# A change to a kernel

A Trainium2 kernel in Tile for eight cores. Each change is traced through the code before it is run; then its result is given, and at the end why.

## The inputs

From the reference program:

~~~python
D_MODEL = 1024
BATCH = 1
SEQ = 256
DEPTH = 2
CTX_LEN = 256
GRID_W = 64
N_HEADS = 8
Q_LORA = 384
KV_LORA = 256
QK_NOPE = 64
QK_ROPE = 32
V_DIM = 64
QK_DIM = QK_NOPE + QK_ROPE
ROPE_BASE = 10000.0
Q_BLOCK = 128
F_GROUPS = 4
F_GROUP_W = 128
F_WIDTH = F_GROUPS * F_GROUP_W
RNN_WIDTH = 512
RNN_HEADS = 8
RNN_BLOCK = RNN_WIDTH // RNN_HEADS
RNN_CONV = 4
LRU_C = 8.0
D_FF = 2816
FFN_CONV = 3
N_BRANCH = 3
N_MOD = 6
EPS = 1e-6
IN_SIZES = (Q_LORA, KV_LORA, QK_ROPE, F_WIDTH, RNN_WIDTH, RNN_WIDTH, N_BRANCH * D_MODEL)
D_IN = Q_LORA + KV_LORA + QK_ROPE + F_WIDTH + 2 * RNN_WIDTH + N_BRANCH * D_MODEL
kernel_name = 'hybrid_mla_fnet_rglru_prefix_dit'
~~~

The reference program's inputs, by name, type and shape, before any split over the cores:

~~~text
x: bfloat16 [1, 256, 1024]
c: bfloat16 [1, 1024]
ctx: bfloat16 [1, 256, 1024]
c_ctx: bfloat16 [1024]
w_ada: bfloat16 [2, 1024, 6144]
b_ada: bfloat16 [2, 6144]
norm_mix: bfloat16 [2, 1024]
norm_ffn: bfloat16 [2, 1024]
w_in: bfloat16 [2, 1024, 5280]
q_norm: bfloat16 [2, 384]
kv_norm: bfloat16 [2, 256]
w_uq: bfloat16 [2, 384, 8, 96]
w_ukv: bfloat16 [2, 256, 8, 128]
w_o_attn: bfloat16 [2, 512, 1024]
w_o_fourier: bfloat16 [2, 512, 1024]
rnn_conv_w: bfloat16 [2, 4, 512]
rnn_conv_b: bfloat16 [2, 512]
rg_w_a: bfloat16 [2, 2, 8, 64, 64]
rg_b_a: bfloat16 [2, 2, 512]
rg_w_x: bfloat16 [2, 2, 8, 64, 64]
rg_b_x: bfloat16 [2, 2, 512]
rg_lambda: bfloat16 [2, 2, 512]
w_o_rnn: bfloat16 [2, 512, 1024]
w_out: bfloat16 [2, 1024, 1024]
w_up: bfloat16 [2, 1024, 5632]
ffn_conv_w: bfloat16 [2, 3, 5632]
ffn_conv_b: bfloat16 [2, 5632]
w_down: bfloat16 [2, 2816, 1024]
final_norm: bfloat16 [1024]
~~~

## The kernel

This version passes the check below. Parts that the changes do not touch are left out, as marked.

~~~python
from contextlib import ExitStack
import numpy as np
import ml_dtypes
import concourse.bass as bass
import concourse.tile as tile
from concourse import mybir
AF = mybir.ActivationFunctionType
ALU = mybir.AluOpType
AX = mybir.AxisListType
F32 = mybir.dt.float32
BF = mybir.dt.bfloat16
I32 = mybir.dt.int32
HF = mybir.dt.float16
GROUPS = [list(range(8))]
ALL = ("core_a", "core_b", "hbm")
T = 256
EPS = 1e-6
MT = (128, 128, 96)
def input_shard_spec():
    return {
        "c": (None, ALL), "c_ctx": (ALL,), "w_ada": (None, ALL, None),
# ... lines 22 to 26 left out
        "norm_ffn": (None, ALL), "rnn_conv_w": (None, None, ALL), "rnn_conv_b": (None, ALL),
        "rg_b_a": (None, None, ALL), "rg_b_x": (None, None, ALL), "rg_lambda": (None, None, ALL),
        "final_norm": (ALL,),
    }
VROWS = {}
_n = 0
for _k, _c in (("mix", 1), ("ffn", 1), ("bada", 6), ("qn", 3), ("kvn", 2), ("cw", 4), ("cb", 1), ("ba", 1), ("bx", 1),
               ("lam", 1)):
    VROWS[_k] = (_n, _c)
    _n += 2 * _c
VFIN = _n
NV = _n + 1
def _tables():
    w = np.arange(128)
    ang = 2 * np.pi * np.outer(w, w) / 128
    cs = np.zeros((2, 128, 128), np.float64)
    for h in range(2):
        cs[h, :, :64] = np.cos(ang[:, 64 * h:64 * h + 64]) / np.sqrt(128)
        cs[h, :, 64:] = np.sin(ang[:, 64 * h:64 * h + 64]) / np.sqrt(128)
# ... lines 46 to 51 left out
    rc = np.zeros((128, T)); rc[:64] = 1; rc[64:80] = np.cos(a); rc[80:96] = np.cos(a)
# ... lines 53 to 58 left out
    st = np.zeros((128, 64)); st[np.arange(64), np.arange(64)] = 1; st[64 + np.arange(64), np.arange(64)] = 1
    tab = np.concatenate([np.eye(128), selk, rot, st, rc, rs, dl], 1)
    return tab.astype(np.float16), cs.astype(np.float16)
TAB_ID, TAB_SELK, TAB_ROT, TAB_ST, TAB_RC, TAB_RS, TAB_DL = 0, 128, 224, 256, 320, 576, 832
def kernel(tc, ins, outs):
    with ExitStack() as ctx:
        _Kernel(tc, ins, outs, ctx).run()
class _Kernel:
    def __init__(self, tc, ins, outs, ctx):
        self.tc, self.nc, self.ins, self.out = tc, tc.nc, ins, outs[0]
# ... lines 69 to 76 stand in the diff
    def const(self, name, shape, dt=BF):
        return self.cp.tile(shape, dt, name=name)
    SHARED = {"prx": "mf", "pd": "lg", "sq": "ub", "zg": "lg", "xt0": "gyf", "xt1": "gyr", "xsq": "lg", "fo0": "gyf", "fo1": "gyr"}
    def act(self, name, s, shape, dt=HF):
        self.nuid += 1
        return self.ap.tile(shape, dt, name=f"{name}{s}_{self.nuid}", tag=f"{self.SHARED.get(name, name)}{s}")
    def tmp(self, name, shape, dt=HF):
        return self.wk.tile(shape, dt, name=name, tag=name)
    def ps(self, shape, dt=F32, pool=None):
        self.nuid += 1
        pool = pool or self.pm
        tag = "mm" if pool is self.pm else "at"
# ... lines 89 to 93 left out
    def exchange(self, sends, stream):
        with self.tc.collective(replica_groups=GROUPS, shared_outs=[d for d, *_ in sends], sems=len(sends), stream=stream) as cc:
            for i, (d, src, kind, pat, sizes) in enumerate(sends):
                inc = cc.remote_dma_broadcast_einops(d, src, remote_sem=cc.sems[i], sizes=sizes, **{kind: pat})
                cc.wait_inc(cc.sems[i], inc, acquire=[d])
    def load(self, name, shape, src, dt=BF, tag=None, throttle=False):
        t = self.cp.tile(shape, dt, name=name, tag=tag or name)
        self.dma(t[:], src, throttle)
        return t
    def dma(self, out, src, throttle=True):
# ... lines 104 to 127 stand in the diff
        nc.scalar.dma_start(out=self.tab[:, 0:128], in_=tsrc[:, 0:128])
        self.badaD = self.const("badaD", [128, 12, 8])
        bsrc = ins["b_ada"].rearrange("l (i p t) -> p (l i) t", p=128, t=8)
        nc.scalar.dma_start(out=self.badaD[:, 0:2, :], in_=bsrc[:, 0:2, :])
        self.nmixD = self.const("nmixD", [128, 8])
        nc.scalar.dma_start(out=self.nmixD[:], in_=ins["norm_mix"][0].rearrange("(p t) -> p t", t=8))
        pid = self.pid = nc.sync.partition_id()
        self.half = nc.sync.snap(pid % 2)
        self.grp = nc.sync.snap(pid // 2)
# ... lines 137 to 156 stand in the diff
        self.load_ada(1, 1)
        self.load_win(1, (0, 2, 1))
        self.load_small(1)
        self.load_win(1, (3, 4, 5))
        self.load_big(1, "o")
        self.load_big(1, "up")
    def load_ada(self, l, h):
        wa = self.ins["w_ada"]
        n = 4 if h else 2
        t = self.wada[l][h] = self.cp.tile([128, 1024 * n], BF, name=f"wada{l}{h}", tag="wadaB" if h else "wadaA")
        for j in range(0, n, 2):
            self.dma(t[:, 1024 * j:1024 * j + 2048], wa[l, :, 2048 * h + 1024 * j:2048 * h + 1024 * j + 2048])
    def load_win(self, l, which):
        nc, pid = self.nc, self.pid
        w = self.ins["w_in"][l].rearrange("(p t) c -> p t c", t=8)
        t = self.win.setdefault(l, {})
# ... lines 173 to 211 stand in the diff
        self.wukv[l] = self.load(f"wukv{l}", [128, 2, 128], ins["w_ukv"][l].rearrange("(t p) h e -> p t (h e)", p=128), throttle=th)
    def load_big(self, l, part):
        ins, pid = self.ins, self.pid
        if l == 0 and part == "o":
            self.wo, self.wout, self.wup, self.wdn = {}, {}, {}, {}
        if part == "o":
            self.wo[l] = [self.load(f"wo{l}{i}", [128, 4, 128], ins[k][l].rearrange("(p q) c -> p q c", q=4), throttle=True)
                          for i, k in enumerate(("w_o_attn", "w_o_fourier", "w_o_rnn"))]
            self.wout[l] = self.load(f"wout{l}", [128, 8, 128], ins["w_out"][l].rearrange("(p t) c -> p t c", t=8), throttle=True)
        else:
            up = ins["w_up"][l].rearrange("(p t) c -> p t c", t=8)
            self.wup[l] = [self.const(f"wup{l}{h}", [128, 8, 352]) for h in range(2)]
            for h in (1, 0):
                for t in (0, 4):
                    self.dma(self.wup[l][h][:, t:t + 4, :], up[:, t:t + 4, bass.ds(pid * 352 + 2816 * h, 352)])
    def load_down(self, l):
        ins = self.ins
        self.wdn[l] = self.cp.tile([128, 3, 1024], BF, name=f"wdn{l}", tag="wadaB" if l else "wdn0")
        self.dma(self.wdn[l][:, 0:2, :], ins["w_down"][l, 0:256, :].rearrange("(t p) c -> p t c", p=128))
        self.dma(self.wdn[l][0:96, 2, :], ins["w_down"][l, 256:352, :])
    def consts(self):
        nc = self.nc
        self.ident = self.tab[:, TAB_ID:TAB_ID + 128]
        self.ones = self.const("ones", [128, 128])
        nc.vector.memset(self.ones[:], 1.0)
        self.onesh = self.const("onesh", [128, 128], HF)
        nc.vector.memset(self.onesh[:], 1.0)
        self.tiny = self.const("tinyc", [128, 1], F32)
        nc.vector.memset(self.tiny[:], 0.0)
    def rsqrt(self, parts, n, tag):
        nc = self.nc
        x = self.tmp(f"{tag}x", [128, n], F32)
# ... lines 244 to 255 stand in the diff
        for i in range(2):
            self.nc.vector.tensor_scalar(out=d[:, i, :], in0=self.ident, scalar1=cols[:, i:i + 1], scalar2=None, op0=ALU.mult)
        return d
    def vec(self, key, l, i=0, p0=0, p1=128):
        b, n = VROWS[key]
        k = b + l * n + i
        return self.vcol[p0:p1, k:k + 1]
    def prep_vecs(self):
        nc = self.nc
        ps = self.ps([128, 128])
        nc.tensor.matmul(ps[:], self.vrow[:], self.ident, start=True, stop=True)
        self.vcol = self.const("vcol", [128, 128], F32)
        nc.vector.tensor_copy(self.vcol[:], ps[:])
        pf = self.ps([128, 6, 8])
        for m in range(6):
# ... lines 271 to 279 stand in the diff
        t2 = self.const("sp2", [128, 2], F32)
        nc.vector.tensor_scalar(out=t1[:], in0=lam, scalar1=-1.0, scalar2=None, op0=ALU.mult)
        nc.vector.tensor_tensor(out=t2[:], in0=lam, in1=t1[:], op=ALU.min)
        nc.scalar.activation(t2[:], t2[:], AF.Exp)
        nc.scalar.activation(t2[:], t2[:], AF.Ln, bias=1.0)
        nc.vector.tensor_scalar(out=t1[:], in0=t1[:], scalar1=0.0, scalar2=None, op0=ALU.max)
        nc.vector.tensor_tensor(out=t2[:], in0=t1[:], in1=t2[:], op=ALU.add)
# ... lines 287 to 290 left out
        b, _ = VROWS["ba"]
        self.hb = self.const("hb", [128, 4], F32)
        nc.vector.tensor_scalar(out=self.hb[:], in0=self.vcol[:, b:b + 4], scalar1=0.5, scalar2=None, op0=ALU.mult)
    def prep_layer(self, l):
# ... lines 295 to 298 left out
        for k in range(4):
            for h in range(2):
                nc.vector.tensor_scalar(out=d[:, k, h, :], in0=self.ident[0:64, 0:64], scalar1=self.vec("cw", l, k, 0, 64),
                                        scalar2=None, op0=ALU.mult)
        self.dconv[l] = d
        wq = self.const(f"wqf{l}", [128, 3, 96], HF)
        for t in range(3):
            nc.vector.tensor_scalar(out=wq[:, t, :], in0=self.wuq[l][:, t, :], scalar1=self.vec("qn", l, t),
                                    scalar2=None, op0=ALU.mult)
        r = self.wrot[l] = self.const(f"wrot{l}", [128, 3, 32], HF)
        nc.vector.tensor_scalar(out=r[:, :, 0:16], in0=wq[:, :, 80:96], scalar1=-1.0, scalar2=None, op0=ALU.mult)
        nc.vector.tensor_copy(r[:, :, 16:32], wq[:, :, 64:80])
        wk = self.const(f"wk{l}", [128, 2, 128], HF)
        for t in range(2):
            nc.vector.tensor_scalar(out=wk[:, t, :], in0=self.wukv[l][:, t, :], scalar1=self.vec("kvn", l, t), scalar2=None, op0=ALU.mult)
        self.wk_ = getattr(self, "wk_", {})
        self.wk_[l] = wk
# ... lines 316 to 328 stand in the diff
        t = self.const("csil_t", [128, 2], F32)
        nc.scalar.activation(t[:], self.csb[:], AF.Tanh, scale=0.5)
        nc.vector.scalar_tensor_tensor(out=t[:], in0=t[:], scalar=1.0, in1=self.csb[:], op0=ALU.add, op1=ALU.mult)
        self.csil = self.const("csil", [128, 2], HF)
        nc.vector.tensor_scalar(out=self.csil[:], in0=t[:], scalar1=0.5, scalar2=None, op0=ALU.mult)
        self.modD, self.modO = {}, {}
    def wada_cols(self, l, i, sl):
# ... lines 336 to 338 left out
    def ada(self, l, chD, chO, name):
# ... lines 340 to 342 left out
        if chD:
            n = len(chD)
            pD = self.ps([128, n * 16])
            for a, i in enumerate(chD):
                for t in range(8):
                    c = (a * 8 + t) * 2
                    nc.tensor.matmul(pD[:, c:c + 2], self.wada_cols(l, i, slice(t, 1024, 8)), self.csil[:], start=True, stop=True)
# ... lines 350 to 352 left out
            sends.append((gD[:], sD[:], "repeat", "R p f -> S p R f", None))
        if chO:
            m = len(chO)
            pO = self.ps([128, 8, m * 2])
            for a, i in enumerate(chO):
                for g in range(8):
                    nc.tensor.matmul(pO[:, g, 2 * a:2 * a + 2], self.wada_cols(l, i, slice(128 * g, 128 * g + 128)), self.csil[:],
# ... lines 360 to 363 left out
            sends.append((gO[:], sO[:], "rearrange", "R p S f -> S p R f", None))
        self.exchange(sends, "ada")
        if chD:
            r = self.const(f"rD{name}", [128, n * 16], F32)
            nc.vector.tensor_reduce(out=r[:], in_=gD[:].rearrange("p r f -> p f r"), axis=AX.X, op=ALU.add)
            for a, i in enumerate(chD):
                mD = self.const(f"mD{l}{i}", [128, 8, 2], F32)
                for s in range(2):
                    nc.vector.tensor_tensor(out=mD[:, :, s], in0=r[:, a * 16:a * 16 + 16].rearrange("p (t s) -> p t s", s=2)[:, :, s],
                                            in1=self.badaD[:, 6 * l + i, :], op=ALU.add)
                self.modD[l, i] = mD
        if chO:
            r = self.const(f"rO{name}", [128, m * 2], F32)
            nc.vector.tensor_reduce(out=r[:], in_=gO[:].rearrange("p r f -> p f r"), axis=AX.X, op=ALU.add)
            for a, i in enumerate(chO):
                mO = self.const(f"mO{l}{i}", [128, 2], F32)
                nc.vector.tensor_scalar(out=mO[:], in0=r[:, 2 * a:2 * a + 2], scalar1=self.vec("bada", l, i), scalar2=None, op0=ALU.add)
# ... lines 381 to 385 left out
        for i, key in ((1, "mix"), (4, "ffn")):
            if i in chO:
                g = self.const(f"gs{l}{i}", [128, 2], F32)
                nc.vector.tensor_scalar(out=g[:], in0=self.modO[l, i][:], scalar1=1.0, scalar2=self.vec(key, l), op0=ALU.add, op1=ALU.mult)
                self.modO[l, i] = g
    def bias_rows(self, l, which):
        nc = self.nc
        sh = self.const(f"sh{l}{which}", [128, 8, 2], HF)
        i = 0 if which == "mix" else 3
        nc.vector.tensor_copy(sh[:], self.modD[l, i][:])
        ps = self.ps([128, 6, 2])
        b = self.const(f"bias{l}{which}", [128, 6, 2], F32)
        for m in range(6):
            if which == "mix":
                n, w = 128, lambda t: self.win[l][m][:, t, :]
            else:
# ... lines 402 to 409 stand in the diff
            self.bmixh = hb
        else:
            nb = self.const(f"nb{l}", [128, 6, 2], HF)
# ... lines 413 to 424 stand in the diff
        nc = self.nc
# ... lines 426 to 432 stand in the diff
        nc = self.nc
        po = self.ps([128, 2, 128])
        for i in range(2):
            nc.tensor.matmul(po[:, i, :], self.xo[:, 2 * s + i, :], self.ident, start=True, stop=True)
        xr = self.act("xres", s, [128, T], F32)
        nc.vector.tensor_copy(xr[:], po[:].rearrange("p i t -> p (i t)"))
        self.st[s]["xr"] = xr
    def mod0(self, s):
        nc = self.nc
        if s == 0:
            self.gsD = self.const("gsD", [128, 8, 2], F32)
            for k in range(2):
                nc.vector.scalar_tensor_tensor(out=self.gsD[:, :, k], in0=self.modD[0, 1][:, :, k], scalar=1.0, in1=self.nmixD[:],
                                               op0=ALU.add, op1=ALU.mult)
        h = self.act("zf", s, [128, 8, T])
        dx = self.st[s]["dx"]
        for t2 in range(4):
            pt = self.ps([128, 2, T])
            for k in range(2):
                for i in range(2):
                    nc.tensor.matmul(pt[:, k, 128 * i:128 * i + 128], self.xt[s, i][:, 2 * t2 + k::8], dx[:, i, :], start=True, stop=True)
            for k in range(2):
                t = 2 * t2 + k
                if k:
                    nc.scalar.activation(h[:, t, :], pt[:, k, :], AF.Identity, scale=self.gsD[:, t, s:s + 1], bias=self.modD[0, 0][:, t, s:s + 1])
                else:
                    nc.vector.tensor_scalar(out=h[:, t, :], in0=pt[:, k, :], scalar1=self.gsD[:, t, s:s + 1],
                                            scalar2=self.modD[0, 0][:, t, s:s + 1], op0=ALU.mult, op1=ALU.add)
        self.st[s]["zf"] = h
    def proj(self, l, s, m, n=128):
        ps = self.ps([128, T])
# ... lines 464 to 467 left out
        r = self.tmp("rsp", [128, T], F32)
        self.nc.vector.tensor_tensor(out=r[0:n, :], in0=ps[0:n, :], in1=self.st[s]["rs"][0:n, :], op=ALU.mult)
        return r
    def with_bias(self, l, s, m, out, src, p0=0, p1=128):
        if l == 0:
            self.nc.scalar.copy(out, src)
        else:
            self.nc.scalar.activation(out, src, AF.Identity, bias=self.bmix[p0:p1, m, s:s + 1])
    def latents(self, l, s):
        src = self.proj(l, s, 0)
        lat = self.act("lat", s, [128, T])
        self.with_bias(l, s, 0, lat[:], src[:])
        lg = self.act("lg", s, [128, 8, T])
        self.exchange([(lg[:], lat[:], "repeat", "R p f -> S p R f", None)], f"s{s}")
        self.st[s]["lg"] = lg
    def fourier(self, l, s):
        nc = self.nc
        src = self.proj(l, s, 1)
        uf = self.act("uf", s, [128, T])
        self.with_bias(l, s, 1, uf[:], src[:])
        pz = self.ps([128, 2, 128], pool=self.pa)
        for i in range(2):
            nc.tensor.matmul(pz[:, i, :], uf[:, 128 * i:128 * i + 128], self.cs[:], start=True, stop=True)
        z = self.act("fz", s, [128, 2, 128])
        nc.vector.tensor_copy(z[:], pz[:])
        py = self.ps([64, T], pool=self.pa)
        self.mms(py[:], [(z[:, i, 64 * k:64 * k + 64], self.tab[:, TAB_DL + (2 * i + k) * T:TAB_DL + (2 * i + k + 1) * T])
                         for i in range(2) for k in range(2)])
        yf = self.act("yf", s, [64, T])
        nc.scalar.copy(yf[:], py[:])
        self.st[s]["yf"] = yf
    def rnn(self, l, s, full=True):
        nc = self.nc
        st = self.st[s]
        src = self.proj(l, s, 2, 128 if full else 64)
        u2 = self.act("u2", s, [64, T + 3])
# ... lines 504 to 515 stand in the diff
        nc.vector.tensor_scalar(out=u[:], in0=pc[:], scalar1=self.vec("cb", l), scalar2=None, op0=ALU.add)
        pr = self.ps([128, T], pool=self.pa)
        nc.tensor.matmul(pr[:], self.wga[l][:].rearrange("p d j -> p (d j)"), u[0:64, :], start=True, stop=True)
        px = self.ps([128, T], pool=self.pa)
        nc.tensor.matmul(px[:], self.wgx[l][:].rearrange("p d j -> p (d j)"), u[0:64, :], start=True, stop=True)
        tr = self.act("tr", s, [128, T], F32)
        nc.scalar.activation(tr[:], pr[:], AF.Tanh, scale=0.5, bias=self.hb[:, l:l + 1])
        ti = self.tmp("ti", [128, T])
        nc.scalar.activation(ti[:], px[:], AF.Tanh, scale=0.5, bias=self.hb[:, 2 + l:3 + l])
        th = self.act("th", s, [128, T], F32)
        nc.scalar.activation(th[:], tr[:], AF.Tanh, scale=self.hcn[:, l:l + 1], bias=self.hcn[:, l:l + 1])
# ... lines 527 to 534 stand in the diff
        a = self.act("ra", s, [128, T], F32)
        nc.scalar.activation(a[:], st["tr"][:], AF.Exp, scale=self.hc[:, l:l + 1], bias=self.hc[:, l:l + 1])
        v = self.act("rv", s, [128, T], F32)
        nc.gpsimd.tensor_tensor(out=v[:], in0=a[:], in1=a[:], op=ALU.mult)
        nc.vector.scalar_tensor_tensor(out=v[:], in0=v[:], scalar=1.0, in1=st["th"][:], op0=ALU.add, op1=ALU.mult)
        st.update(a=a, v=v)
    def rnn_sqrt(self, s):
        v = self.st[s]["v"]
        self.nc.scalar.activation(v[:], v[:], AF.Sqrt, scale=0.25, bias=self.tiny[:])
    def rnn_scan(self, l, s, full=True):
        nc = self.nc
        st = self.st[s]
# ... lines 547 to 553 left out
        nc.vector.tensor_tensor_scan(out=h[0:64, :], data0=a[0:64, :], data1=bt[0:64, :], initial=i0, op0=ALU.mult, op1=ALU.add)
        nc.vector.tensor_tensor_scan(out=h[64:128, ::-1], data0=a[64:128, ::-1], data1=bt[64:128, ::-1], initial=i1,
                                     op0=ALU.mult, op1=ALU.add)
# ... lines 557 to 560 left out
        if full:
            ph = self.ps([64, T], pool=self.pa)
            nc.tensor.matmul(ph[:], self.tab[:, TAB_ST:TAB_ST + 64], h[:], start=True, stop=True)
            yr = self.act("yr", s, [64, T])
            nc.vector.tensor_tensor(out=yr[:], in0=ph[:], in1=st["gu"][64:128, :], op=ALU.mult)
            st["yr"] = yr
    def gates(self, l, s):
        nc = self.nc
        g = self.act("gt", s, [128, 3, T])
        for i in range(3):
            src = self.proj(l, s, 3 + i)
            if l == 0:
                nc.scalar.activation(g[:, i, :], src[:], AF.Tanh, scale=0.5)
            else:
                nc.scalar.activation(g[:, i, :], src[:], AF.Tanh, scale=0.5, bias=self.bmixh[:, i, s:s + 1])
        self.st[s]["gt"] = g
    def qkv(self, l, s, with_q=True):
        nc = self.nc
        st = self.st[s]
        lg = st["lg"]
        if s == 0:
# ... lines 582 to 591 stand in the diff
                pqr = self.ps([96, T], pool=self.pa)
                self.mms(pqr[64:96, :], [(self.wrot[l][:, t, :], lg[:, t, :]) for t in range(3)])
# ... lines 594 to 608 stand in the diff
        pb = self.ps([64, T], pool=self.pa)
        for i in range(2):
            nc.tensor.matmul(pb[:, 128 * i:128 * i + 128], self.onesh[:, 0:64], dk[:, i, :], start=True, stop=True)
        rb = self.tmp("rkb", [64, T], F32)
        nc.scalar.copy(rb[:], pb[:])
        if with_q:
            q = self.act("q", s, [96, T])
            if s == 0:
                nc.vector.tensor_copy(q[:], pq[:])
            else:
                nc.vector.tensor_tensor(out=q[:], in0=pq[:], in1=self.tab[0:96, TAB_RC:TAB_RC + T], op=ALU.mult)
                rt = self.tmp("rt", [96, T])
# ... lines 621 to 627 stand in the diff
        nc.vector.tensor_tensor(out=K[0:64, :], in0=pk[:], in1=rb[:], op=ALU.mult)
        if s == 0:
            nc.vector.tensor_copy(K[64:96, :], lg[0:32, 5, :])
        else:
            pkr = self.ps([96, T], pool=self.pa)
            nc.tensor.matmul(pkr[64:96, :], self.tab[0:32, TAB_ROT:TAB_ROT + 32], lg[0:32, 5, :], start=True, stop=True)
            rt = self.tmp("rt", [96, T])
            nc.vector.tensor_tensor(out=rt[64:96, :], in0=pkr[64:96, :], in1=rs_t, op=ALU.mult)
            r2 = self.tmp("rt2", [96, T])
            nc.vector.tensor_tensor(out=r2[64:96, :], in0=lg[0:32, 5, :], in1=rc_t, op=ALU.mult)
            nc.vector.tensor_tensor(out=K[64:96, :], in0=r2[64:96, :], in1=rt[64:96, :], op=ALU.add)
        pv = self.ps([128, 2, 64], pool=self.pa)
        for i in range(2):
            self.mms(pv[:, i, :], [(lg[:, 3 + t, 128 * i:128 * i + 128], self.wk_[l][:, t, 64:128]) for t in range(2)])
        for i in range(2):
            nc.scalar.activation(self.V[:, 2 * s + i, :], pv[:, i, :], AF.Copy, scale=rkv[:, i:i + 1])
    def attend(self, l, s):
        nc = self.nc
        st = self.st[s]
        nk = 4 if s else 2
        pyt = self.ps([64, T], pool=self.pa)
        for i in range(2):
            p = self.ps([128, nk * 128], pool=self.pa)
            nc.tensor.matmul(p[:], st["q"][:, 128 * i:128 * i + 128], self.K[:, 0:nk * 128], start=True, stop=True)
            mx = self.tmp("mx", [128, 1], F32)
            nc.vector.reduce_max(mx[:], p[:], axis=AX.X)
            nc.vector.tensor_scalar(out=mx[:], in0=mx[:], scalar1=-1.0, scalar2=st["qsc"][:, i:i + 1], op0=ALU.mult, op1=ALU.mult)
            pr = self.tmp("pr", [128, nk * 128])
            sm = self.tmp("sm", [128, 1], F32)
            nc.scalar.activation(pr[:], p[:], AF.Exp, scale=st["qsc"][:, i:i + 1], bias=mx[:], accum_out=sm[:])
            nc.vector.reciprocal(sm[:], sm[:])
            dg = self.tmp("dg", [128, 128])
            nc.vector.tensor_scalar(out=dg[:], in0=self.ident, scalar1=sm[:], scalar2=None, op0=ALU.mult)
            pt = self.ps([128, nk, 128], pool=self.pa)
# ... lines 662 to 668 stand in the diff
        st["ya"] = ya
    def send_y(self, l, s):
        st = self.st[s]
        sends = []
        st["yg"] = {}
        for i, k in ((1, "yf"), (2, "yr"), (0, "ya")):
            g = self.act(f"g{k}", s, [128, 4, T])
            sends.append((g[:], st[k][:], "repeat", "R (p q) f -> S (R p) q f", {"p": 16, "q": 4}))
            st["yg"][i] = g
        self.exchange(sends, f"s{s}")
    def merge(self, l, s):
        nc = self.nc
        st = self.st[s]
        g = st["gt"]
        parts = []
        for i in (1, 2, 0):
            ps = self.ps([128, T])
            self.mms(ps[:], [(self.wo[l][i][:, q, :], st["yg"][i][:, q, :]) for q in range(4)])
            m = self.tmp(f"mg{i}", [128, T])
            nc.vector.scalar_tensor_tensor(out=m[:], in0=g[:, i, :], scalar=1.0, in1=ps[:], op0=ALU.add, op1=ALU.mult)
            parts.append(m)
        m = self.act("mgd", s, [128, T])
        nc.vector.tensor_tensor(out=parts[0][:], in0=parts[0][:], in1=parts[1][:], op=ALU.add)
        nc.vector.tensor_tensor(out=m[:], in0=parts[0][:], in1=parts[2][:], op=ALU.add)
        mf = self.act("mf", s, [128, 8, T])
        self.exchange([(mf[:], m[:], "repeat", "R (p t) f -> S (R p) t f", {"p": 16, "t": 8})], f"s{s}")
        ps = self.ps([128, T])
        self.mms(ps[:], [(self.wout[l][:, t, :], mf[:, t, :]) for t in range(8)])
        self.residual(l, s, ps, self.modO[l, 2])
    def residual(self, l, s, ps, gate):
        xr = self.st[s]["xr"]
        self.nc.vector.scalar_tensor_tensor(out=xr[:], in0=ps[:], scalar=gate[:, s:s + 1], in1=xr[:], op0=ALU.mult, op1=ALU.add)
    def send_z(self, l, s, gs):
        nc = self.nc
        st = self.st[s]
# ... lines 704 to 711 left out
        rc = self.rms_cols(cg)
        d = self.diag2(rc, "dz")
# ... lines 714 to 717 left out
        nc.scalar.copy(rs[:], pss[:])
        st.update(zf=zf, rs=rs)
    def sumsq(self, s):
        nc = self.nc
        sq = self.tmp("zsq", [128, T], BF)
        nc.scalar.activation(sq[:], self.st[s]["xr"][:], AF.Square)
        pc = self.ps([128, 2])
        for i in range(2):
            nc.tensor.matmul(pc[:, i:i + 1], sq[:, 128 * i:128 * i + 128], self.ones[:, 0:1], start=True, stop=True)
        col = self.act("col", s, [128, 2], F32)
        nc.vector.tensor_copy(col[:], pc[:])
        return col
    def rms_cols(self, cg):
        ssum = self.tmp("ssum", [128, 2], F32)
        self.nc.vector.tensor_reduce(out=ssum[:], in_=cg[:].rearrange("p r i -> p i r"), axis=AX.X, op=ALU.add)
        return self.rsqrt([(0, 2, ssum[:], 1.0 / 1024)], 2, "nz")
    def ffn_up(self, l, s):
        nc = self.nc
        st = self.st[s]
        ub = self.act("ub", s, [128, 6, T + 2])
        for c in (0, T + 1):
            nc.gpsimd.tensor_copy(ub[:, :, c:c + 1], self.nb[l][:, :, s:s + 1])
        act = self.act("fa", s, [128, 3, T], BF)
        for j in range(3):
            n = MT[j]
            gl = None
            for h in (1, 0):
# ... lines 745 to 748 left out
                pc = self.ps([128, T], pool=self.pa)
                self.mms(pc[0:n, :], [(self.dffn[l][0:n, m, k, 0:n], ub[0:n, m, k:k + T]) for k in range(3)])
                if h == 1:
                    gl = self.tmp("gl", [128, T])
                    nc.scalar.activation(gl[0:n, :], pc[0:n, :], AF.Gelu_apprx_tanh, bias=self.cbt[l][0:n, m, s:s + 1])
                else:
                    nc.vector.scalar_tensor_tensor(out=act[0:n, j, :], in0=pc[0:n, :], scalar=self.cbt[l][0:n, m, s:s + 1], in1=gl[0:n, :],
                                                   op0=ALU.add, op1=ALU.mult)
        st["fa"] = act
    def ffn_down(self, l, s):
        nc = self.nc
        st = self.st[s]
        act = st["fa"]
        pd = self.act("pd", s, [128, 8, T], BF)
        for g in range(8):
            ps = self.ps([128, T])
            self.mms(ps[:], [(self.wdn[l][0:MT[k], k, 128 * g:128 * g + 128], act[0:MT[k], k, :]) for k in range(3)])
            if g % 2:
                nc.vector.tensor_copy(pd[:, g, :], ps[:])
            else:
                nc.scalar.copy(pd[:, g, :], ps[:])
        pr = self.act("prx", s, [128, 8, T], BF)
        self.exchange([(pr[:], pd[:], "rearrange", "R p S f -> S p R f", None)], f"s{s}")
        ps = self.ps([128, T])
        self.mms(ps[:], [(self.ident, pr[:, r, :]) for r in range(8)])
        self.residual(l, s, ps, self.modO[l, 5])
    def final(self):
# ... lines 776 to 778 left out
        nc.vector.tensor_scalar(out=z[:], in0=xr[:], scalar1=self.vcol[:, VFIN:VFIN + 1], scalar2=None, op0=ALU.mult)
        col = self.sumsq(1)
        pt = self.ps([128, 2, 128], HF)
        for i in range(2):
            nc.tensor.transpose(pt[:, i, :], z[:, 128 * i:128 * i + 128], self.ident)
        zt = self.const("fzt", [128, 2, 128], HF)
        nc.vector.tensor_copy(zt[:], pt[:])
# ... lines 786 to 790 left out
        for i in range(2):
            o = self.act(f"fo{i}", 1, [128, 1024], BF)
            if i:
                nc.scalar.activation(o[:], zg[:, i, :, :].rearrange("p r f -> p (r f)"), AF.Copy, scale=rs[:, i:i + 1])
# ... lines 795 to 797 left out
    def run(self):
        self.load_start()
        self.consts()
        with self.tc.manual_schedule(engines={mybir.EngineType.Activation}):
            self.body()
    def mixer(self, l, both):
        qs = (0, 1) if both else (1,)
# ... lines 805 to 821 stand in the diff
        self.ada(0, [0, 1], [], "a")
        for s in range(2):
            self.x_stats(s)
        for s in range(2):
            self.mod0(s)
            self.latents(0, s)
# ... lines 828 to 842 stand in the diff
        self.prep_layer(1)
        self.bias_rows(1, "mix")
        self.bias_rows(1, "ffn")
        self.prep_ffn(1)
        for s in range(2):
            self.ffn_down(0, s)
            self.send_z(1, s, self.modO[1, 1])
# ... lines 850 to 857 left out
~~~

## The check

Each version is built for the chip and then run in the instruction-level simulator with its race detector on. The run must end, and the outputs must be finite and agree with the reference within bounds. A version can fail by a data race, a semaphore race, a deadlock, NaN or inf, wrong values, a read of memory that it has not written, or a refusal by the build. The simulator fills memory that was never written with NaN and refuses most reads of bytes that still belong to an earlier tile. Tile gives a tile its slot at its first write; tiles of one tag take their slots in the order in which the code first writes them, while other ready work may be reordered; a deadlock over slots is found when the kernel is built. The race detector takes semaphore waits and drains, with what follows from them, as order. Queue order serves between TensorE's matmuls and transposes, except in the row-tile case below; on another engine it does not order a compute instruction's write after an earlier compute instruction's read, whatever the distance. It also counts as data races, when nothing orders them, two engines on one PSUM bank and 32-partition quadrant, reads included; two matmuls from different row tiles of one tiling mode into one bank and quadrant; and two Pool instructions in which different Q7 cores both read or both write the same 16 partitions, the cores being counted from each operand's start partition. A wait on an engine's compute instruction covers its earlier compute instructions. Most reads of SBUF or PSUM bytes last written under another tensor's name are refused, padding included.

## Change 1, to the kernel above

~~~diff
--- before.py
+++ after.py
@@ -69,8 +69,8 @@
         self.cp = ctx.enter_context(tc.sbuf_pool(name="const", bufs=1))
         self.ap = ctx.enter_context(tc.sbuf_pool(name="acts", bufs=1))
         self.wk = ctx.enter_context(tc.sbuf_pool(name="work", bufs=2))
-        self.pm = ctx.enter_context(tc.psum_pool(name="pmm", bufs=5))
-        self.pa = ctx.enter_context(tc.psum_pool(name="patt", bufs=3))
+        self.pm = ctx.enter_context(tc.psum_pool(name="pmm", bufs=3))
+        self.pa = ctx.enter_context(tc.psum_pool(name="patt", bufs=5))
         self.st = [{}, {}]
         self.nuid = 0
         self.inflight = []
@@ -104,24 +104,26 @@
         i = self.nc.sync.dma_start(out=out, in_=src)
         if throttle:
             q = self.inflight
-            if len(q) >= 3:
-                self.tc.add_manual_dep(i.ins, q[-3].ins.name, mybir.DependencyInfo(mybir.DependencyClass.Sync, mybir.DependencyReason.DATA),
+            if len(q) >= 2:
+                self.tc.add_manual_dep(i.ins, q[-2].ins.name, mybir.DependencyInfo(mybir.DependencyClass.Sync, mybir.DependencyReason.DATA),
                                        reason="bounded prefetch")
             q.append(i)
         return i
     def load_start(self):
         nc, ins = self.nc, self.ins
         self.csb = self.const("csb", [128, 2])
-        nc.scalar.dma_start(out=self.csb[:, 0:1], in_=ins["c_ctx"].rearrange("(p o) -> p o", o=1))
-        nc.scalar.dma_start(out=self.csb[:, 1:2], in_=ins["c"].rearrange("o p -> p o"))
+        nc.sync.dma_start(out=self.csb[:, 0:1], in_=ins["c_ctx"].rearrange("(p o) -> p o", o=1))
+        nc.sync.dma_start(out=self.csb[:, 1:2], in_=ins["c"].rearrange("o p -> p o"))
         self.wada = [[None] * 2, [None] * 2]
         wa = ins["w_ada"]
         self.wada[0][0] = self.load("wada00", [128, 2048], wa[0, :, 0:2048], tag="wadaA")
         self.xt = {}
+        for i in range(2):
+            for s, nm in ((0, "ctx"), (1, "x")):
+                self.xt[s, i] = self.act(f"xt{i}", s, [128, 1024], BF)
         for s, nm in ((0, "ctx"), (1, "x")):
             for i in range(2):
-                t = self.xt[s, i] = self.act(f"xt{i}", s, [128, 1024], BF)
-                nc.sync.dma_start(out=t[:], in_=ins[nm][0, 128 * i:128 * i + 128, :])
+                nc.sync.dma_start(out=self.xt[s, i][:], in_=ins[nm][0, 128 * i:128 * i + 128, :])
         tab, cs = _tables()
         tsrc = nc.inline_tensor(tab, name="tabs")
         self.tab = self.const("tab", list(tab.shape), HF)
@@ -137,20 +139,20 @@
         self.win = {}
         self.load_win(0, (0,))
         self.load_vecs()
-        self.load_win(0, (2, 1))
-        nc.sync.dma_start(out=self.tab[:, 128:], in_=tsrc[:, 128:])
+        self.load_win(0, (2,))
         self.load_small(0)
+        self.load_win(0, (1,))
+        self.dma(self.tab[:, 128:], tsrc[:, 128:])
         cst = nc.inline_tensor(cs, name="dftw")
-        self.cs = self.load("cs", [128, 128], cst[bass.ds(self.half, 1), :, :].rearrange("h p c -> (h p) c"), HF)
+        self.cs = self.load("cs", [128, 128], cst[bass.ds(self.half, 1), :, :].rearrange("h p c -> (h p) c"), HF, throttle=True)
         self.load_win(0, (3, 4, 5))
+        self.load_ada(0, 1)
+        for i in (3, 6, 9):
+            self.dma(self.badaD[:, i:i + 1, :], bsrc[:, i:i + 1, :])
         self.xo = self.const("xo", [128, 4, 128])
         for s, nm in ((0, "ctx"), (1, "x")):
-            nc.sync.dma_start(out=self.xo[:, 2 * s:2 * s + 2, :],
-                              in_=ins[nm][0].rearrange("(i p) d -> p i d", p=128)[:, :, bass.ds(pid * 128, 128)])
-        for i in (3, 6, 9):
-            nc.sync.dma_start(out=self.badaD[:, i:i + 1, :], in_=bsrc[:, i:i + 1, :])
+            self.dma(self.xo[:, 2 * s:2 * s + 2, :], ins[nm][0].rearrange("(i p) d -> p i d", p=128)[:, :, bass.ds(pid * 128, 128)])
         self.load_big(0, "o")
-        self.load_ada(0, 1)
         self.load_big(0, "up")
         self.load_down(0)
         self.load_ada(1, 0)
@@ -173,39 +175,39 @@
         for m in which:
             t[m] = self.const(f"win{l}{m}", [128, 8, 128])
             if m == 2:
-                self.dma(t[2][:, :, 0:64], w[:, :, bass.ds(pid * 64 + 1184, 64)], l > 0)
-                self.dma(t[2][:, :, 64:128], w[:, :, bass.ds(pid * 64 + 1696, 64)], l > 0)
+                self.dma(t[2][:, :, 0:64], w[:, :, bass.ds(pid * 64 + 1184, 64)])
+                self.dma(t[2][:, :, 64:128], w[:, :, bass.ds(pid * 64 + 1696, 64)])
             else:
                 off = pid * 128 if m == 0 else self.grp * 128 + 672 if m == 1 else pid * 128 + 2208 + 1024 * (m - 3)
-                self.dma(t[m][:], w[:, :, bass.ds(off, 128)], l > 0)
+                self.dma(t[m][:], w[:, :, bass.ds(off, 128)])
     def load_vecs(self):
         nc, ins, pid = self.nc, self.ins, self.pid
         V = self.vrow = self.const("vrow", [128, 128])
         nc.vector.memset(V[:], 0.0)
-        def put(key, src, c0=0, c1=128):
+        def put(key, src, c0=0, c1=128, eng=nc.scalar):
             b, n = VROWS[key]
-            nc.sync.dma_start(out=V[b:b + 2 * n, c0:c1], in_=src)
-        put("mix", ins["norm_mix"][:, bass.ds(pid * 128, 128)])
-        put("ffn", ins["norm_ffn"][:, :])
-        put("bada", ins["b_ada"].rearrange("l (i d) -> (l i) d", d=1024)[:, bass.ds(pid * 128, 128)])
-        put("qn", ins["q_norm"].rearrange("l (t p) -> (l t) p", p=128))
-        put("kvn", ins["kv_norm"].rearrange("l (t p) -> (l t) p", p=128))
+            eng.dma_start(out=V[b:b + 2 * n, c0:c1], in_=src)
+        put("lam", ins["rg_lambda"].rearrange("l d j -> l (d j)"))
         put("cw", ins["rnn_conv_w"].rearrange("l t c -> (l t) c"), 0, 64)
         for h in range(2):
             put("cb", ins["rnn_conv_b"][:, :], 64 * h, 64 * h + 64)
         put("ba", ins["rg_b_a"].rearrange("l d j -> l (d j)"))
         put("bx", ins["rg_b_x"].rearrange("l d j -> l (d j)"))
-        put("lam", ins["rg_lambda"].rearrange("l d j -> l (d j)"))
+        put("qn", ins["q_norm"].rearrange("l (t p) -> (l t) p", p=128))
+        put("kvn", ins["kv_norm"].rearrange("l (t p) -> (l t) p", p=128))
+        put("ffn", ins["norm_ffn"][:, :])
+        nc.scalar.dma_start(out=V[VFIN:VFIN + 1, :], in_=ins["final_norm"].rearrange("(o c) -> o c", o=1))
+        put("mix", ins["norm_mix"][:, bass.ds(pid * 128, 128)], eng=nc.sync)
+        put("bada", ins["b_ada"].rearrange("l (i d) -> (l i) d", d=1024)[:, bass.ds(pid * 128, 128)], eng=nc.sync)
         self.frow = self.const("frow", [8, 2, 352])
         for h in range(2):
             nc.sync.dma_start(out=self.frow[0:6, h, :], in_=ins["ffn_conv_w"].rearrange("l t c -> (l t) c")[:, bass.ds(pid * 352 + 2816 * h, 352)])
             nc.sync.dma_start(out=self.frow[6:8, h, :], in_=ins["ffn_conv_b"][:, bass.ds(pid * 352 + 2816 * h, 352)])
-        nc.sync.dma_start(out=V[VFIN:VFIN + 1, :], in_=ins["final_norm"].rearrange("(o c) -> o c", o=1))
     def load_small(self, l):
         ins = self.ins
         if l == 0:
             self.wuq, self.wukv, self.wga, self.wgx = {}, {}, {}, {}
-        th = l > 0
+        th = True
         self.wga[l] = self.load(f"wga{l}", [64, 2, 64], ins["rg_w_a"][l].rearrange("d h i j -> i (d h) j"), throttle=th)
         self.wgx[l] = self.load(f"wgx{l}", [64, 2, 64], ins["rg_w_x"][l].rearrange("d h i j -> i (d h) j"), throttle=th)
         self.wuq[l] = self.load(f"wuq{l}", [128, 3, 96], ins["w_uq"][l].rearrange("(t p) h e -> p t (h e)", p=128), throttle=th)
@@ -244,12 +246,7 @@
         for lo, hi, src, sc in parts:
             nc.vector.tensor_scalar(out=x[:, lo:hi], in0=src, scalar1=sc, scalar2=EPS, op0=ALU.mult, op1=ALU.add)
         y = self.tmp(f"{tag}y", [128, n], F32)
-        nc.vector.tensor_scalar(out=y[:].bitcast(I32), in0=x[:].bitcast(I32), scalar1=-0.5, scalar2=1597463007.0, op0=ALU.mult, op1=ALU.add)
-        t = self.tmp(f"{tag}t", [128, n], F32)
-        for _ in range(3):
-            nc.vector.tensor_tensor(out=t[:], in0=y[:], in1=y[:], op=ALU.mult)
-            nc.vector.scalar_tensor_tensor(out=t[:], in0=t[:], scalar=-0.5, in1=x[:], op0=ALU.mult, op1=ALU.mult)
-            nc.vector.scalar_tensor_tensor(out=y[:], in0=t[:], scalar=1.5, in1=y[:], op0=ALU.add, op1=ALU.mult)
+        nc.gpsimd.tensor_scalar(out=y[:], in0=x[:], scalar1=-0.5, scalar2=None, op0=ALU.pow)
         return y
     def diag2(self, cols, tag):
         d = self.tmp(tag, [128, 2, 128])
@@ -271,9 +268,9 @@
             n = MT[m % 3]
             nc.tensor.matmul(pf[0:n, m, :], self.frow[:, m // 3, 128 * (m % 3):128 * (m % 3) + n], self.ident[0:8, 0:8], start=True, stop=True)
         self.fcol = self.const("fcol_", [128, 6, 8], F32)
-        for m in range(6):
-            n = MT[m % 3]
-            nc.vector.tensor_copy(self.fcol[0:n, m, :], pf[0:n, m, :])
+        for p, js in ((128, slice(0, 2)), (96, slice(2, 3))):
+            v = lambda x: x[0:p].rearrange("p (h j) s -> p h j s", h=2)[:, :, js, :]
+            nc.vector.tensor_copy(v(self.fcol), v(pf))
         b, _ = VROWS["lam"]
         lam = self.vcol[:, b:b + 2]
         t1 = self.const("sp1", [128, 2], F32)
@@ -316,13 +313,13 @@
         self.wqf = getattr(self, "wqf", {})
         self.wqf[l] = wq
     def prep_ffn(self, l):
-        nc = self.nc
+        eng = self.nc.gpsimd if l else self.nc.vector
         d = self.const(f"dffn{l}", [128, 6, 3, 128])
-        for m in range(6):
+        for m in (3, 0, 4, 1, 5, 2):
             n = MT[m % 3]
             for k in range(3):
-                nc.vector.tensor_scalar(out=d[0:n, m, k, 0:n], in0=self.ident[0:n, 0:n], scalar1=self.fcol[0:n, m, 3 * l + k:3 * l + k + 1],
-                                        scalar2=None, op0=ALU.mult)
+                eng.tensor_scalar(out=d[0:n, m, k, 0:n], in0=self.ident[0:n, 0:n], scalar1=self.fcol[0:n, m, 3 * l + k:3 * l + k + 1],
+                                  scalar2=None, op0=ALU.mult)
         self.dffn[l] = d
     def silu_c(self):
         nc = self.nc
@@ -402,8 +399,8 @@
                 n = MT[m % 3]
                 w = lambda t: self.wup[l][m // 3][:, t, 128 * (m % 3):128 * (m % 3) + n]
             self.mms(ps[0:n, m, :], [(w(t), sh[:, t, :]) for t in range(8)])
-            nc.vector.tensor_copy(b[0:n, m, :], ps[0:n, m, :])
         if which == "mix":
+            nc.vector.tensor_copy(b[:], ps[:])
             self.bmix = b
             hb = self.const(f"bmixh{l}", [128, 3, 2], F32)
             nc.vector.tensor_scalar(out=hb[:], in0=b[:, 3:6, :], scalar1=0.5, scalar2=None, op0=ALU.mult)
@@ -413,12 +410,16 @@
             cb = self.const(f"cbt{l}", [128, 6, 2], F32)
             sw = self.const(f"sw{l}", [128, 6], F32)
             nc.gpsimd.memset(nb[:], 0.0)
-            for m in range(6):
-                n = MT[m % 3]
-                nc.vector.tensor_reduce(out=sw[0:n, m:m + 1], in_=self.fcol[0:n, m, 3 * l:3 * l + 3], axis=AX.X, op=ALU.add)
-                nc.vector.tensor_scalar(out=nb[0:n, m, :], in0=b[0:n, m, :], scalar1=-1.0, scalar2=None, op0=ALU.mult)
-                nc.vector.tensor_scalar(out=cb[0:n, m, :], in0=b[0:n, m, :], scalar1=sw[0:n, m:m + 1],
-                                        scalar2=self.fcol[0:n, m, 6 + l:7 + l], op0=ALU.mult, op1=ALU.add)
+            for p, js in ((128, slice(0, 2)), (96, slice(2, 3))):
+                v = lambda x: x[0:p].rearrange("p (h j) s -> p h j s", h=2)[:, :, js, :]
+                fc = v(self.fcol)
+                swv = sw[0:p].rearrange("p (h j) -> p h j", h=2)[:, :, js]
+                nc.vector.tensor_reduce(out=swv, in_=fc[:, :, :, 3 * l:3 * l + 3], axis=AX.X, op=ALU.add)
+                nc.vector.tensor_copy(v(b), v(ps))
+                nc.vector.tensor_scalar(out=v(nb), in0=v(ps), scalar1=-1.0, scalar2=None, op0=ALU.mult)
+                for k in range(2):
+                    nc.vector.tensor_tensor(out=v(cb)[:, :, :, k], in0=v(b)[:, :, :, k], in1=swv, op=ALU.mult)
+                    nc.vector.tensor_tensor(out=v(cb)[:, :, :, k], in0=v(cb)[:, :, :, k], in1=fc[:, :, :, 6 + l], op=ALU.add)
             self.nb, self.cbt = getattr(self, "nb", {}), getattr(self, "cbt", {})
             self.nb[l], self.cbt[l] = nb, cb
     def x_stats(self, s):
@@ -426,7 +427,11 @@
         ss = self.const(f"ss{s}", [128, 2], F32)
         j = self.act("xsq", s, [128, 2, 1024], BF)
         for i in range(2):
-            nc.scalar.activation(j[:, i, :], self.xt[s, i][:], AF.Square, accum_out=ss[:, i:i + 1])
+            if s == 0:
+                nc.scalar.activation(j[:, i, :], self.xt[s, i][:], AF.Square, accum_out=ss[:, i:i + 1])
+            else:
+                nc.vector.tensor_tensor_reduce(out=j[:, i, :], in0=self.xt[s, i][:], in1=self.xt[s, i][:], scale=1.0, scalar=0.0,
+                                               op0=ALU.mult, op1=ALU.add, accum_out=ss[:, i:i + 1])
         rs = self.rsqrt([(0, 2, ss[:], 1.0 / 1024)], 2, "nx")
         self.st[s]["dx"] = self.diag2(rs, "dx")
     def x_own(self, s):
@@ -504,12 +509,20 @@
         nc.vector.memset(u2[:, 0:2], 0.0)
         nc.vector.memset(u2[:, T + 2:T + 3], 0.0)
         self.with_bias(l, s, 2, u2[:, 2:T + 2], src[0:64, :], 0, 64)
+        st.update(ugp=src, u2=u2)
+    def rnn_gelu(self, l, s, full):
+        nc = self.nc
+        src = self.st[s]["ugp"]
         if full:
-            gu = self.act("gu", s, [128, T])
+            gu = self.st[s]["gu"] = self.act("gu", s, [128, T])
             if l == 0:
                 nc.scalar.activation(gu[64:128, :], src[64:128, :], AF.Gelu_apprx_tanh)
             else:
                 nc.scalar.activation(gu[64:128, :], src[64:128, :], AF.Gelu_apprx_tanh, bias=self.bmix[64:128, 2, s:s + 1])
+    def rnn_gate(self, l, s):
+        nc = self.nc
+        st = self.st[s]
+        u2 = st["u2"]
         pc = self.ps([128, T], pool=self.pa)
         self.mms(pc[:], [(self.dconv[l][:, k, :, :].rearrange("p h c -> p (h c)"), u2[:, k:k + T]) for k in range(4)])
         u = self.act("uc", s, [128, T])
@@ -527,8 +540,6 @@
         b1 = self.act("rb", s, [128, T], F32)
         nc.vector.scalar_tensor_tensor(out=b1[:], in0=ti[:], scalar=1.0, in1=u[:], op0=ALU.add, op1=ALU.mult)
         st.update(tr=tr, th=th, b1=b1)
-        if full:
-            st["gu"] = gu
     def rnn_exp(self, l, s):
         nc = self.nc
         st = self.st[s]
@@ -582,10 +593,10 @@
             self.K = self.ap.tile([96, 2 * T], HF, name="Kb", tag="Kb")
             self.V = self.ap.tile([128, 4, 64], HF, name="Vb", tag="Vb")
         K = self.K[:, s * T:s * T + T]
-        q0 = 0 if with_q else 3
         sq = self.act("sq", s, [128, 5, T], BF)
-        nc.vector.tensor_tensor(out=sq[:, q0:5, :], in0=lg[:, q0:5, :], in1=lg[:, q0:5, :], op=ALU.mult)
+        nc.vector.tensor_tensor(out=sq[:, 3:5, :], in0=lg[:, 3:5, :], in1=lg[:, 3:5, :], op=ALU.mult)
         if with_q:
+            nc.gpsimd.tensor_tensor(out=sq[:, 0:3, :], in0=lg[:, 0:3, :], in1=lg[:, 0:3, :], op=ALU.mult)
             pq = self.ps([96, T], pool=self.pa)
             self.mms(pq[:], [(self.wqf[l][:, t, :], lg[:, t, :]) for t in range(3)])
             if s:
@@ -594,15 +605,11 @@
         pc = self.ps([128, 4], pool=self.pa)
         for i in range(2):
             self.mms(pc[:, 2 + i:3 + i], [(sq[:, 3 + t, 128 * i:128 * i + 128], self.ones[:, 0:1]) for t in range(2)])
-            if with_q:
+        rkv = self.rsqrt([(0, 2, pc[:, 2:4], 1.0 / 256)], 2, "nk")
+        if with_q:
+            for i in range(2):
                 self.mms(pc[:, i:i + 1], [(sq[:, t, 128 * i:128 * i + 128], self.ones[:, 0:1]) for t in range(3)])
-        parts = [(2, 4, pc[:, 2:4], 1.0 / 256)]
-        if with_q:
-            parts.append((0, 2, pc[:, 0:2], 1.0 / 384))
-            rc = self.rsqrt(parts, 4, "nq")
-            rkv = rc[:, 2:4]
-        else:
-            rc = rkv = self.rsqrt([(0, 2, pc[:, 2:4], 1.0 / 256)], 2, "nk")
+            rq = self.rsqrt([(0, 2, pc[:, 0:2], 1.0 / 384)], 2, "nq")
         rc_t = self.tab[64:96, TAB_RC:TAB_RC + T]
         rs_t = self.tab[64:96, TAB_RS:TAB_RS + T]
         dk = self.diag2(rkv, "dk")
@@ -621,7 +628,7 @@
                 nc.vector.tensor_tensor(out=rt[64:96, :], in0=pqr[64:96, :], in1=rs_t, op=ALU.mult)
                 nc.vector.tensor_tensor(out=q[64:96, :], in0=q[64:96, :], in1=rt[64:96, :], op=ALU.add)
             qsc = self.act("qsc", s, [128, 2], F32)
-            nc.vector.tensor_scalar(out=qsc[:], in0=rc[:, 0:2], scalar1=96.0 ** -0.5, scalar2=None, op0=ALU.mult)
+            nc.vector.tensor_scalar(out=qsc[:], in0=rq[:], scalar1=96.0 ** -0.5, scalar2=None, op0=ALU.mult)
             st.update(q=q, qsc=qsc)
         pk = self.ps([64, T], pool=self.pa)
         self.mms(pk[:], [(self.wk_[l][:, t, 0:64], lg[:, 3 + t, :]) for t in range(2)])
@@ -662,7 +669,8 @@
             for k in range(nk):
                 nc.tensor.matmul(pt[:, k, :], pr[:, 128 * k:128 * k + 128], dg[:], start=True, stop=True)
             pts = self.tmp("pts", [128, nk, 128])
-            nc.scalar.copy(pts[:], pt[:])
+            nc.scalar.copy(pts[:, 0:nk // 2, :], pt[:, 0:nk // 2, :])
+            nc.vector.tensor_copy(pts[:, nk // 2:nk, :], pt[:, nk // 2:nk, :])
             self.mms(pyt[:, 128 * i:128 * i + 128], [(self.V[:, k, :], pts[:, k, :]) for k in range(nk)])
         ya = self.act("ya", s, [64, T])
         nc.vector.tensor_copy(ya[:], pyt[:])
@@ -805,17 +813,22 @@
         for s in range(2):
             self.rnn(l, s, full=(s in qs))
         for s in range(2):
+            self.rnn_gelu(l, s, s in qs)
+        for s in range(2):
+            self.rnn_gate(l, s)
+        for s in range(2):
             self.rnn_exp(l, s)
         for s in range(2):
+            self.qkv(l, s, with_q=(s in qs))
+        for s in qs:
+            self.fourier(l, s)
+            self.gates(l, s)
+        for s in range(2):
             self.rnn_sqrt(s)
         for s in range(2):
-            self.qkv(l, s, with_q=(s in qs))
             self.rnn_scan(l, s, full=(s in qs))
-            if s in qs:
-                self.fourier(l, s)
         for s in qs:
             self.attend(l, s)
-            self.gates(l, s)
             self.send_y(l, s)
     def body(self):
         self.silu_c()
@@ -828,15 +841,15 @@
         self.prep_vecs()
         self.prep_layer(0)
         self.mixer(0, True)
+        self.ada(0, [3], [2, 4, 5], "b")
         for s in range(2):
             self.x_own(s)
-        self.ada(0, [3], [2, 4, 5], "b")
+        self.prep_ffn(0)
         self.bias_rows(0, "ffn")
-        self.prep_ffn(0)
+        self.ada(1, [0, 3], [1, 2, 4, 5], "c")
         for s in range(2):
             self.merge(0, s)
             self.send_z(0, s, self.modO[0, 4])
-        self.ada(1, [0, 3], [1, 2, 4, 5], "c")
         self.load_down(1)
         for s in range(2):
             self.ffn_up(0, s)
~~~

### Trace

1. Diff in order.
- PSUM pools: `pmm` goes from 5 to 3, `patt` from 3 to 5.
- `dma`: throttle distance goes from 3 to 2.
- `load_start`: `csb` moves to the sync queue; `xt` tiles are made in a new loop order; loads are reordered and throttled; `xo` and `badaD` use `self.dma`.
- `load_win`, `load_small`: always throttled.
- `load_vecs`: most rows of `vrow` go to the scalar queue.
- `rsqrt`: one Pool `pow` replaces the integer seed and three iterations.
- `prep_vecs`, `bias_rows`: per-`m` operations become two strided ones.
- `prep_ffn`: Pool for layer 1.
- `x_stats`: Vector `tensor_tensor_reduce` for s=1.
- `rnn` splits into `rnn`, `rnn_gelu`, `rnn_gate`.
- `qkv`: `sq` is split between Vector and Pool, and there are two rsqrt calls.
- `attend`: the `pts` copy is split between ACT and Vector.
- `mixer`, `body`: stages are reordered.

2. PSUM total: 3+5 = 8 tiles of at most one bank. `[128, nk, 128]` F32 with nk=4 is 2048 bytes, and `[128, 2, T]` F32 is also 2048. It fits in 8 banks.

3. Can three `pmm` banks starve? In `rnn` the value `src = self.proj(l, s, 2, ...)` now lives until `rnn_gelu`. Lines 464 to 467 are left out, so for l=0 it may be the PSUM tile itself. Then s=0 and s=1 hold two banks; `rnn_gelu` for both follows before any other `pmm` tile is written, since `rnn_gate` uses `pool=self.pa`. Two of three are held, and the ACT order (copy 0, copy 1, gelu 0, gelu 1) frees them. For l=1 the holder is `rsp` from `work`, bufs=2: two tiles, and the third is first written in `fourier`, after the gelus. In layer 1, s=0 has `full` false and its src has its last read in `with_bias`. `ada` holds pD and pO, two. `merge` consumes each ps before the next matters. The inside of `send_z` (704-711) is left out; its printed part shows no simultaneous holding beyond pss.

4. `patt` with 5: `qkv` s=1 writes pq, pqr, pc, pb, pk, pkr, pv in that order. The sixth, pkr, needs one free bank, and pq's can come free: its reader `nc.vector.tensor_tensor(out=q[:], in0=pq[:]...` needs only pq and the table. No circle. `attend` holds pyt, p, pt, which is at most five with the next p.

5. Throttle: DMA i waits for `q[-2]`, always an earlier DMA. The slot waits are on `wadaA` and `wadaB`. `load_ada(0, 1)` fills wadaB; `load_ada(1, 1)` must wait for `ada(0, [3], [2, 4, 5], "b")`, whose inputs (wadaB, `badaD` column 3) come earlier on the queue. Are loads behind the blocked one needed by ada b? Those are `load_win(1, ...)`, `load_small(1)` and layer-1 big weights, none read before ada b. `ada(1, ...)` now precedes `merge(0)`; it reads wada of layer 1, whose wait is on ada b only. `load_down(1)` reuses wadaB after ada c in code order. The wdn0 tile has its own tag. No cycle.

6. `badaD` columns used: 6l+i for chD: 0, 1, 3, 6, 9. `[:, 0:2, :]` and the loop `(3, 6, 9)` cover them. `bsrc` is defined earlier in the same function.

7. `load_vecs`: are dynamic offsets taken on the right engine? `pid` comes from `nc.sync.partition_id()`. The two puts with `bass.ds(pid * 128, 128)` carry `eng=nc.sync`; the scalar ones have static slices. All keys remain: lam, cw, cb twice, ba, bx, qn, kvn, ffn, mix, bada, plus VFIN. The memset precedes them in code, so Tile's tracking orders the DMAs after it. `cs` uses `self.half`, a sync snap, on the sync queue.

8. `rsqrt`: Vector writes `x` into SBUF, Pool reads x and writes y, both SBUF F32 at partition 0, so there is no Pool access to PSUM. x > 0 since EPS is added; x^-0.5 is the value that the iterations approximated. Every column is written: each caller passes (0, 2) with n=2. Whether Pool accepts `pow` the Trainium skill does not say.

9. Strided views: `x[0:p].rearrange("p (h j) s -> p h j s", h=2)[:, :, js, :]`, with m = 3h+j. p=128 takes j=0,1, hence m=0,1,3,4; p=96 takes j=2, hence m=2,5. pf is written for exactly `0:n` of each m with MT = (128, 128, 96), so no unwritten row is read. In the ffn bias, `sw` reduces columns 3l..3l+2, and cb = b·sw + fcol[6+l], as before. `nb` from ps times -1 equals the old negation; for m=2,5 its rows 96-127 stay zero from the Pool memset that precedes. In the mix branch `b[:]` copies all 128 rows, and there n=128 for every m.

10. Pool additions: `prep_ffn(1)` reads ident and fcol and writes dffn, all from partition 0; each Q7 core keeps its own 16 partitions. The `sq[:, 0:3, :]` product reads lg, also from partition 0. For layer 1, s=0 without q, sq columns 0:3 stay unwritten; the only readers of them, `sq[:, t, ...]`, are under `if with_q`.

11. qkv's `pc`: TensorE writes columns 2:4, Vector reads them, then TensorE writes 0:2 into the same bank. Could the second matmuls collide with the read? The tile is one tensor, and Tile orders any same-bank pair of two engines within it. Starting a group clears bits, not data (the Trainium skill, PSUM), so columns 2:4 survive. `qsc` now takes `rq[:]` with scale 1/384, and rkv has 1/256: the same values as the old column slices.

12. `attend`: ACT copies `pt[:, 0:nk // 2, :]` and Vector the rest of one bank. Reads on two engines do collide on hardware (the Trainium skill, PSUM). pt is one tile, so the bank-level dependency serializes the two copies; `mod0` alternates the two engines over one pt in the same form. pts halves: nk=2 gives 0 and 1; nk=4 gives 0:2 and 2:4; all columns are written before the V products.

13. `x_stats` s=1: in0 and in1 are the same bf16 tile, product summed into F32 `ss`, scale 1.0 and start 0.0. That is the sum of squares ACT gave. The output j is bf16 scratch, never read; the accumulator is F32.

14. Split rnn: `rnn_gate` uses u2 from st, and its b1 and th code names neither src nor `full`. `rnn_scan` reads `st["gu"][64:128, :]`; `rnn_gelu` writes those rows and sets the key when full. The new mixer order puts exp, qkv, fourier and gates before sqrt and scan: v is made in `rnn_exp`, sqrt reads it later, scan after that. ACT's fixed order never asks for something produced behind it: qkv needs only lg; gates need zf, rs; `send_y` needs yf, yr, ya, all earlier.

15. `body`: `ada(1, ...)` before the merges only needs csil, weights and vcol. `prep_ffn(0)` needs fcol, from `prep_vecs`. All cores issue collectives in the same order.

16. Weighing: no fault was followed to failure. The riskiest access is the two-engine read of `pt`, closed by Tile's same-bank ordering within one tensor; next are the longer-held src tiles, closed by `rnn_gelu` standing before further tiles. Left over are the legality of Pool `pow` and the unseen lines of `send_z` with three banks. The forecast is a pass.

Verdict before the run: it passes the check (chance of passing: 82 in 100).

### Result

The version was refused by the build.

~~~text
AssertionError: tensor_scalar on nc.gpsimd: op0=pow and op1=bypass must each be one of bypass, add, subtract, mult, max, min, is_equal, is_gt, is_ge, is_le, is_lt, the Pool engine's TENSOR_SCALAR op set (neuron-cc: NCC_IXCG966 "Instruction engine check failed (Pool)"; a bit-vector op pair is a Vector-engine-only form there, NCC_IBIR766). not_equal and the bit-vector ops run on nc.vector.tensor_scalar; divide, pow, mod and abs_max on neither engine's tensor_scalar
~~~

## Trying a fix

The message refuses a `tensor_scalar` on `nc.gpsimd` with op0=pow and op1=bypass, because pow is outside the Pool engine's listed set. That is the line which the change put into `rsqrt`: `nc.gpsimd.tensor_scalar(out=y[:], in0=x[:], scalar1=-0.5, scalar2=None, op0=ALU.pow)`. Its first caller in `body` is `x_stats(0)`. Step 8 left the legality of pow open. The message adds that pow runs on neither engine's `tensor_scalar`, so moving the line to `nc.vector` would not help. A repair has to form x^-0.5 from permitted operations. The integer seed and three iterations that the line replaced do this with mult and add on Vector. Restoring them inside `rsqrt` serves all callers. The other printed Pool `tensor_scalar`, in `prep_ffn`, uses mult, which is listed.

~~~diff
--- before.py
+++ after.py
@@ -247,5 +247,10 @@
             nc.vector.tensor_scalar(out=x[:, lo:hi], in0=src, scalar1=sc, scalar2=EPS, op0=ALU.mult, op1=ALU.add)
         y = self.tmp(f"{tag}y", [128, n], F32)
-        nc.gpsimd.tensor_scalar(out=y[:], in0=x[:], scalar1=-0.5, scalar2=None, op0=ALU.pow)
+        nc.vector.tensor_scalar(out=y[:].bitcast(I32), in0=x[:].bitcast(I32), scalar1=-0.5, scalar2=1597463007.0, op0=ALU.mult, op1=ALU.add)
+        t = self.tmp(f"{tag}t", [128, n], F32)
+        for _ in range(3):
+            nc.vector.tensor_tensor(out=t[:], in0=y[:], in1=y[:], op=ALU.mult)
+            nc.vector.scalar_tensor_tensor(out=t[:], in0=t[:], scalar=-0.5, in1=x[:], op0=ALU.mult, op1=ALU.mult)
+            nc.vector.scalar_tensor_tensor(out=y[:], in0=t[:], scalar=1.5, in1=y[:], op0=ALU.add, op1=ALU.mult)
         return y
     def diag2(self, cols, tag):
~~~

No pow remains, and the restored operations stood in the version that passed. They add one small temporary per tag in `work`, a few bytes per partition in each of two slots. The build stopped in `x_stats(0)`, so `tensor_tensor_reduce` for s=1, the strided views and the three `pmm` banks had not been tried. Those hidden risks outweigh any in the restored lines, but a pass is more likely than not. Chance of passing: 72 in 100.

The patched version passed the check.

The run confirms the restored seed and iterations and the rest of change 1 together; it proves no hunk alone, and the patched version was not run on a chip. The patch cures the fault: no refused operation is left. It gives up the single Pool operation in `rsqrt`, so that arithmetic is back on Vector, with the `{tag}t` temporaries. The pools, the split copies and the stage order stay as changed.

## Why change 1 failed

Which operations a `tensor_scalar` accepts is a rule of the instruction on its engine, and `ALU` having a name does not make it legal there. The rule comes from the builder's message and is settled by the engine and the pair `op0`, `op1`; shapes, memory and order play no part. Before the change `rsqrt` was protected because it approximated the same value with mult and add only, on `nc.vector`.

On a chip. The build refuses this version, so no program exists and nothing reaches a chip.

The trace in hindsight. Step 8 reached the right line and then left its legality open; step 16 listed it as left over and still forecast a pass. That forecast in effect took an operation of `ALU` to be legal on any engine that has the instruction. The printed code gave the warning: every other printed `tensor_scalar` uses only mult, add or max, `pow` appears nowhere in the printed kernel before the change, and the old code avoided it with a seed and iterations. That raises the suspicion; the accepted set itself is the builder's rule, printed only in the message.

Step 16 ranked step 12's two-engine read of `pt` as riskiest and step 3's longer-held src tiles next; the patched version keeps both the pool sizes and the split copy, and passes. Step 7's "All keys remain" holds. Three smaller statements were too narrow, without bearing on the result. Step 5 says that the wait of layer 1's wada "is on ada b only", but its first two chunks take the tag `wadaA`, which waits for the earlier `ada(0, [0, 1], [], "a")`. Step 15 says that `ada(1, ...)` "only needs csil, weights and vcol", but its `chD` part also reads `badaD`, in columns 6 and 9. Step 14 says that "qkv needs only lg", but `qkv` also reads the table, `ones` and weights such as `wqf` and `wk_`, which `prep_layer` makes before the mixer.

To carry over. When a change moves a `tensor_scalar` to another engine or gives it a new operation, check each `op0` and `op1` against that engine's accepted set for that very instruction, since some operations, pow among them, run on neither Pool's nor Vector's `tensor_scalar`; an operation new to the kernel and left unresolved there should weigh on the forecast as a build refusal.
